# A change to a kernel

A Trainium2 kernel in raw Bass. Each change is traced through the code before it is run; then its result is given, and at the end why.

## The inputs

From the reference program:

~~~python
D_MODEL = 1024
BATCH = 1
SEQ = 1024
DEPTH = 2
DEC_BATCH = 8
DEC_SEQ = 4
PAST_LEN = 512
PAGE_SIZE = 128
N_MIXERS = 2
N_A_LAYERS = (DEPTH + 1) // 2
N_B_LAYERS = DEPTH // 2
N_HEADS = 8
HEAD_DIM = D_MODEL // N_HEADS
N_KV_HEADS = 2
GROUP = N_HEADS // N_KV_HEADS
IDX_HEADS = 8
IDX_DIM = 64
TOPK_MAX = 256
Q_BLOCK = 128
POOL_WINDOWS = (2, 4, 8, 16)
N_POOL_GROUPS = len(POOL_WINDOWS)
POOL_GROUP_DIM = D_MODEL // N_POOL_GROUPS
POOL_STATE = max(POOL_WINDOWS) - 1
D_FF = 4 * D_MODEL
RMS_EPS = 1e-6
Q_W = N_HEADS * HEAD_DIM
KV_W = N_KV_HEADS * HEAD_DIM
QI_W = IDX_HEADS * IDX_DIM
PROJ_SPLITS = (Q_W, Q_W + KV_W, Q_W + 2 * KV_W, Q_W + 2 * KV_W + QI_W, Q_W + 2 * KV_W + QI_W + IDX_DIM)
D_PROJ = Q_W + 2 * KV_W + QI_W + IDX_DIM + IDX_HEADS
kernel_name = 'dsa_pool_hybrid_step'
_drawn_inputs = setup_inputs
def setup_inputs(seed: int = 0) -> dict:
    key = jax.random.key(seed)
    ks = jax.random.split(key, 24)
    f32 = jnp.float32
    n_pages = PAST_LEN // PAGE_SIZE
    n_used = DEC_BATCH * n_pages
    n_pool = n_used + n_used // 4
    def nrm(k, shape, s):
        return jax.random.normal(k, shape, f32) * s
    page_table = jax.random.permutation(ks[6], n_pool)[:n_used].reshape(DEC_BATCH, n_pages).astype(jnp.int32)
    return {
        'x_prompt': nrm(ks[0], (BATCH, SEQ, D_MODEL), 1.0),
        'x_sample': nrm(ks[1], (DEC_BATCH, DEC_SEQ, D_MODEL), 1.0),
        'cache_k': nrm(ks[2], (N_A_LAYERS, n_pool, PAGE_SIZE, N_KV_HEADS, HEAD_DIM), 1.0),
        'cache_v': nrm(ks[3], (N_A_LAYERS, n_pool, PAGE_SIZE, N_KV_HEADS, HEAD_DIM), 1.0),
        'cache_kidx': nrm(ks[4], (N_A_LAYERS, n_pool, PAGE_SIZE, IDX_DIM), 1.0),
        'state_pool': nrm(ks[5], (N_B_LAYERS, DEC_BATCH, POOL_STATE, D_MODEL), 1.0),
        'page_table': page_table,
        'c_prompt': nrm(ks[7], (BATCH, D_MODEL), 1.0),
        'c_sample': nrm(ks[8], (DEC_BATCH, D_MODEL), 1.0),
        'norm_mix_g': 1.0 + nrm(ks[9], (DEPTH, D_MODEL), 0.05),
        'norm_ffn_g': 1.0 + nrm(ks[10], (DEPTH, D_MODEL), 0.05),
        'w_mod': nrm(ks[11], (DEPTH, D_MODEL, 6 * D_MODEL), 0.5 * D_MODEL ** -0.5),
        'b_mod': nrm(ks[12], (DEPTH, 6 * D_MODEL), 0.02),
        'dsa_w_in': nrm(ks[13], (N_A_LAYERS, D_MODEL, D_PROJ), D_MODEL ** -0.5),
        'dsa_w_o': nrm(ks[14], (N_A_LAYERS, N_HEADS * HEAD_DIM, D_MODEL), (N_HEADS * HEAD_DIM) ** -0.5),
        'pool_w': nrm(ks[15], (N_B_LAYERS, N_POOL_GROUPS, POOL_GROUP_DIM, POOL_GROUP_DIM), POOL_GROUP_DIM ** -0.5),
        'pool_scale': 1.0 + nrm(ks[16], (N_B_LAYERS, D_MODEL), 0.1),
        'w_up': nrm(ks[17], (DEPTH, D_MODEL, D_FF), D_MODEL ** -0.5),
        'w_down': nrm(ks[18], (DEPTH, D_FF, D_MODEL), D_FF ** -0.5),
        'final_norm_g': 1.0 + nrm(ks[19], (D_MODEL,), 0.05),
    }
def setup_inputs(seed=0):
    import zlib
    import numpy as np
    out = dict(_drawn_inputs(seed))
    spreads = {}
    factors = {}
    for name, (base, spread) in spreads.items():
        noise = np.random.default_rng([zlib.crc32(name.encode()), seed]).standard_normal(out[name].shape)
        drawn = base * np.exp(spread * noise) if base else spread * noise
        out[name] = __import__('jax').numpy.asarray(drawn.astype(out[name].dtype))
    for name, factor in factors.items():
        out[name] = (out[name] * factor).astype(out[name].dtype)
    return out
~~~

## The kernel

This version passes the check below. Parts that the changes do not touch are left out, as marked.

~~~python
from contextlib import ExitStack
import numpy as np
import concourse.bass as bass
from concourse import mybir
ALU = mybir.AluOpType
ACT = mybir.ActivationFunctionType
F32 = mybir.dt.float32
F32R = mybir.dt.float32r
I32 = mybir.dt.int32
D = 1024
SEQ = 1024
NB = 8
DT = 4
# ... lines 14 to 23 left out
PS = 15
QW, KW, IW = HEADS * HD, KV * HD, IH * ID
EPS = 1e-6
P = 128
KT8 = D // P
NS = NB * DT
ROWS = SEQ + NS
NC = 3
CW = ROWS // NC
LASTP = SEQ - 2 * CW
TILES = SEQ // P
NVEC = 6 * KT8
UNIT = KT8 * P
SL = PAST + DT
SAMPLE_K = min(TOPK, SL // 4)
SC_ATT = HD ** -0.5
SC_IDX = ID ** -0.5
# ... lines 41 to 51 left out
SR = 4
# ... lines 53 to 56 left out
U_O = U_IN + N_IN
U_POOL = U_O + 16
G_IN = 0
G_O = G_IN + 3 * N_IN
G_POOL = G_O + 24
# ... lines 62 to 71 left out
C_ID, C_CM, C_ONE, C_EH, C_SEL, C_RB, C_CMS, C_INV = 0, 128, 256, 260, 388, 452, 708, 712
# ... lines 73 to 76 left out
BW = P + 16
B_G, B_0, B_S, B_N = 0, 4 * BW, 8 * BW, 8 * BW + 4 * NS
# ... lines 79 to 110 left out
        for first, count in ((B_G, w), (B_0, np.minimum(w, np.arange(BW) + 1))):
# ... lines 112 to 118 left out
def hybrid_step(nc, x_prompt, x_sample, cache_k, cache_v, cache_kidx, state_pool, page_table, c_prompt, c_sample,
# ... lines 120 to 122 left out
    with ctx:
        top = [(nc.sbuf_base + 63) // 64 * 64]
        def at(name, shape, dt, offset):
            assert offset + 4 * int(np.prod(shape[1:])) <= nc.sbuf_usable_end, name
            return nc.alloc_sbuf_tensor_at(name, shape, dt, offset=offset)
# ... lines 128 to 131 left out
        def region(start):
            here = [start]
            def put(name, shape, dt=F32):
                offset = here[0]
                here[0] = (offset + 4 * int(np.prod(shape[1:])) + 31) // 32 * 32
                return at(name, shape, dt, offset)
            return put
        cst = sb("cst", [P, C_ALL])
        mod = sb("mod", [P, 2, NVEC, 9])
# ... lines 141 to 148 left out
        x = sb("x", [P, KT8, ROWS])
        wraw = sb("wraw", [P, 2, UNIT])
        whi = sb("whi", [P, 2, UNIT], F32R)
        wlo = sb("wlo", [P, 2, UNIT], F32R)
        r1 = top[0]
        hhi = sb("hhi", [P, KT8, ROWS], F32R)
        hlo = sb("hlo", [P, KT8, ROWS], F32R)
        s1 = top[0]
        qt = sb("qt", [P, HEADS, ROWS])
        kt = sb("kt", [P, KV, ROWS])
        vr = sb("vr", [P, TILES + 1, KW])
        qi = sb("qi", [P, IH // 2, ROWS])
        kiwi = top[0]
        ki2 = sb("ki2", [P, ROWS])
        wi = sb("wi", [P, ROWS])
        vt = at("vt", [P, KV, ROWS], F32, kiwi)
        put = region(r1)
        mraw = put("mraw", [P, 4, KT8, 256])
        xrow = put("xrow", [P, 4, D])
        sqx = put("sqx", [P, 2, KT8, P])
        vrow = put("vrow", [P, 2, P])
        crow = put("crow", [9, D])
        cexp = put("cexp", [P, KT8 * 9])
        csum = put("csum", [P, KT8 * 9])
        crec = put("crec", [P, KT8 * 9])
# ... lines 174 to 181 stand in the diff
        diag = put("diag", [P, TILES + 1, P])
# ... lines 183 to 195 stand in the diff
        ops = x.manual_sbuf_range[1]
        put = region(xb)
        c1, c5, u2 = (put(name, [P, H2]) for name in ("c1", "c5", "u2"))
        sp7 = put("sp7", [P, 7, H2])
        b12 = put("b12", [P, H2])
        put = region(xb)
        raw_a11, raw_a21, raw_a22, raw_a11_0 = (put(name, [P, KH, KH * P]) for name in (
            "raw_a11", "raw_a21", "raw_a22", "raw_a11_0"))
        assert b12.manual_sbuf_range[1] <= raw_a11_0.manual_sbuf_range[0] and raw_a11_0.manual_sbuf_range[1] <= ops
        OPB = 4 * KH * H2
        o32 = [at(f"o32_{i}", [P, KH, H2], F32, ops + 2 * OPB * i) for i in range(7)]
        olo = [at(f"olo_{i}", [P, KH, H2], F32R, ops + 2 * OPB * i) for i in range(7)]
        ohi = [at(f"ohi_{i}", [P, KH, H2], F32R, ops + 2 * OPB * i + OPB) for i in range(7)]
        out7 = [at(f"out7_{i}", [P, KH, H2], F32, ops + OPB * (6 + i)) for i in range(7)]
        raw_a21_0 = at("raw_a21_0", [P, KH, KH * P], F32, ops + OPB * (6 + 3))
        raw_a22_0 = at("raw_a22_0", [P, KH, KH * P], F32, ops + OPB * (6 + 4))
        raw_a12 = at("raw_a12", [P, KH, KH * P], F32, ops + OPB * 13)
        sq2 = at("sq2", [P, 4, H2], F32, ops + OPB * 13)
        x12 = at("x12", [P, KH, H2], F32, ops + OPB * 13)
        x11 = at("x11", [P, KH, H2], F32, ops + OPB * 4)
        x21 = at("x21", [P, KH, H2], F32, ops + OPB * 12)
        put = region(ops + OPB * 3)
# ... lines 218 to 220 left out
        assert norm2[3].manual_sbuf_range[1] <= ops + OPB * 4
        rb = ops + OPB * 14
        WB = 4 * KH * P
        def ring_base(i):
            return rb + 2 * WB * (i if i < 4 else i + 4 if i < 8 else 15 - i)
        r32 = [at(f"r32_{i}", [P, KH, P], F32, ring_base(i)) for i in range(12)]
        rlo = [at(f"rlo_{i}", [P, KH, P], F32R, ring_base(i)) for i in range(12)]
        rhi = [at(f"rhi_{i}", [P, KH, P], F32R, ring_base(i) + WB) for i in range(12)]
        x22 = at("x22", [P, KH, H2], F32, ring_base(6))
        d_base = [rb + 8 * WB, rb, rb + 16 * WB]
        d32 = [at(f"d32_{i}", [P, KH, KH * P], F32, d_base[i]) for i in range(3)]
        dlo = [at(f"dlo_{i}", [P, KH, KH * P], F32R, d_base[i]) for i in range(3)]
        dhi = [at(f"dhi_{i}", [P, KH, KH * P], F32R, d_base[i] + 4 * WB) for i in range(3)]
        acc2 = at("acc2", [P, 2, H2], F32, rb)
        gated2 = at("gated2", [P, KT8, NS], F32, rb + 24 * WB)
        put = region(r1)
        yrow = put("yrow", [P, 4, D])
        put = region(x.manual_sbuf_range[0])
# ... lines 239 to 253 left out
        put = region(s1)
# ... lines 255 to 257 left out
        put = region(s1)
# ... lines 259 to 268 left out
        put = region(qi.manual_sbuf_range[0])
# ... lines 270 to 272 left out
        put = region(r1)
# ... lines 274 to 280 left out
        put = region(kts.manual_sbuf_range[0])
# ... lines 282 to 285 left out
        put = region(r1)
# ... lines 287 to 291 left out
        def bank(i):
            return pair[i // 2][:, i % 2, :]
        def wide(i):
            return pair[i][:, :, :].rearrange("p a b -> p (a b)")
        ident = cst[:, C_ID:C_ID + P]
# ... lines 297 to 303 left out
        def sem(name):
            return ctx.enter_context(nc.semaphore(name))
# ... lines 306 to 313 left out
        hi_ready, lo_ready = sem("hi_ready"), sem("lo_ready")
        down_ready, down_empty = sem("down_ready"), sem("down_empty")
# ... lines 316 to 319 left out
        t_ready, hh_ready, hs_done, hf_ready = sem("t_ready"), sem("hh_ready"), sem("hs_done"), sem("hf_ready")
        vchain, pchain = sem("vchain"), sem("pchain")
# ... lines 322 to 334 left out
        vpg_in = [sem(f"vpg_in{i}") for i in range(NB)]
# ... lines 336 to 338 left out
        kts_t, kts_done, sqk_done = sem("kts_t"), sem("kts_done"), sem("sqk_done")
        sneg_done, sexp_done, sp_done = sem("sneg_done"), sem("sexp_done"), sem("sp_done")
        spt_t, spt_done, spv_done = sem("spt_t"), sem("spt_done"), sem("spv_done")
        srows_done, sres_t = sem("srows_done"), sem("sres_t")
        lg_ready, lg_relu, lg_used = sem("lg_ready"), sem("lg_relu"), sem("lg_used")
        qk_ready, neg_done, exp_done, rec_done, prob_done = (sem(n) for n in (
            "qk_ready", "neg_done", "exp_done", "rec_done", "prob_done"))
        p_t, p_copied, pv_ready, pv_empty = sem("p_t"), sem("p_copied"), sem("pv_ready"), sem("pv_empty")
# ... lines 347 to 353 stand in the diff
        y_t, y_copied = sem("y_t"), sem("y_copied")
        yst = [sem(f"yst{i}") for i in range(4)]
        y_scaled = sem("y_scaled")
        counts = {"v": 0, "p": 0}
        def signalled(ins, key, signal):
            counts[key] += 1
            ins.then_inc(signal, 1)
            return counts[key]
        def chain(eng, ins, key, signal):
            eng.wait_ge(signal, signalled(ins, key, signal))
# ... lines 364 to 379 left out
        M_PROJ, M_INDEX, M_SELECT = 12, 8, 18
# ... lines 381 to 391 left out
        def mod_product(pe, out, weights, ks=range(KT8)):
# ... lines 393 to 420 left out
        def raw_count(u):
            return 16 * (u // 2 + 1)
        def load_unit(sp, u, dst, src, first=False):
            if not first:
                sp.wait_ge(hi_ready, u - 1)
                sp.wait_ge(lo_ready, u - 1)
# ... lines 427 to 429 left out
        def split_unit_hi(act, u, slot, landed, free):
            act.wait_ge(raw_in[slot], landed)
            if free is not None:
                act.wait_ge(*free)
            act.activation(whi[:, slot, :], wraw[:, slot, :], ACT.Copy).then_inc(hi_ready, 1)
        def split_unit_lo(pool, u, slot):
            pool.wait_ge(hi_ready, u + 1)
            pool.tensor_tensor(wlo[:, slot, :], wraw[:, slot, :], whi[:, slot, :], ALU.subtract).then_inc(lo_ready, 1)
# ... lines 438 to 447 left out
        def products(pe, out, slot, w, cols, ks, hi, lo, c, ready=None):
            wh = whi[:, slot, :].rearrange("p (k c) -> p k c", c=w)
            wl = wlo[:, slot, :].rearrange("p (k c) -> p k c", c=w)
            r = slice(c * CW, (c + 1) * CW)
            for n, (kw, kr) in enumerate(ks):
                if ready is not None:
                    ready(c, kr)
                a, b = wh[:, kw, cols], wl[:, kw, cols]
                pe.matmul(out, a, hi[:, kr, r], start=(n == 0), stop=False)
                pe.matmul(out, a, lo[:, kr, r], start=False, stop=False)
                last = pe.matmul(out, b, hi[:, kr, r], start=False, stop=(n == len(ks) - 1))
            return last
        def residual(dve, g, c, d, layer, gate, ps=None):
            dve.wait_ge(down_ready, g + 1)
            dve.wait_ge(down_empty, g)
            ps = bank(3 + c) if ps is None else ps
            n = CW if c < 2 else LASTP
            xs = x[:, d, c * CW:c * CW + n]
            ins = dve.scalar_tensor_tensor(out=xs, in0=ps[:, 0:n], scalar=mod[:, layer, gate + d, 0:1], in1=xs,
                                           op0=ALU.mult, op1=ALU.add)
            if c == 2:
                tmp = small[:, 32:64]
                dve.tensor_tensor(tmp.rearrange("p (b t) -> p b t", t=DT),
                                  ps[:, LASTP:CW].rearrange("p (b t) -> p b t", t=DT),
                                  mod[:, layer, gate + d, 1:9].unsqueeze(2).to_broadcast([P, NB, DT]),
                                  ALU.mult).then_inc(gated, 1)
                return True
            ins.then_inc(down_empty, 1)
            return False
        def residual_end(dve, gate_count, d):
            dve.wait_ge(gated, gate_count)
            xs = x[:, d, SEQ:ROWS]
            dve.tensor_tensor(xs, xs, small[:, 32:64], ALU.add).then_inc(down_empty, 1)
# ... lines 481 to 487 left out
        def square(act, n, d, c):
            src = x[:, d, c * CW:(c + 1) * CW]
            if d == 0:
                act.activation(acc[:, c, :], src, ACT.Square).then_inc(acc_first, 1)
                return
            i = sq_place(n, d, c)
            if i >= 4:
                act.wait_ge(sq_used, i - 3)
            act.activation(sq[:, i % 4, :], src, ACT.Square).then_inc(sq_ready, 1)
# ... lines 497 to 511 left out
        def norm_tensor(pe, n):
            for t, r in enumerate(ROW0):
                if n:
                    pe.wait_ge(sq_used, sq_place(n, KT8 - 1, (r + P - 1) // CW) + 1)
# ... lines 516 to 549 left out
        def sample_scaled(dve, n, layer, shift, dst):
            four = lambda a: a.rearrange("p k (b t) -> p k b t", t=DT)
            chain(dve, dve.tensor_tensor(ts[:], x[:, :, SEQ:ROWS], roots(dve, n, SEQ, ROWS).unsqueeze(1)
                                         .to_broadcast([P, KT8, NS]), ALU.mult), "v", vchain)
            for t in range(DT):
                src = four(ts[:])[:, :, :, t]
                ins = dve.tensor_tensor(src, src, mod[:, layer, shift + 8:shift + 16, 1:9], ALU.mult)
            chain(dve, ins, "v", vchain)
            for t in range(DT):
                ins = dve.tensor_tensor(four(dst)[:, :, :, t], four(ts[:])[:, :, :, t],
                                        mod[:, layer, shift:shift + 8, 1:9], ALU.add)
            return ins
# ... lines 562 to 568 left out
        def shifted(act, i, layer, shift, dst):
            c, d = divmod(i, KT8)
            w = CW if c < 2 else LASTP
            return act.activation(dst[:, d, c * CW:c * CW + w], tt[:, i % 4, 0:w], ACT.Identity,
                                  bias=mod[:, layer, shift + d, 0:1])
        def split_rows_scalar(act, n, layer, shift):
            for i in range(24):
                if i == 16:
                    act.wait_ge(t_ready, 17)
                    act.activation(hhi[:, :, SEQ:ROWS], ts[:], ACT.Copy).then_inc(hh_ready, 1)
                act.wait_ge(t_ready, i + 1 + i // 16)
                shifted(act, i, layer, shift, hhi).then_inc(hh_ready, 1)
        def split_rows_vector(dve, n, layer, shift):
            def lower(i):
                c, d = divmod(i, KT8)
                w = CW if c < 2 else LASTP
                r = slice(c * CW, c * CW + w)
                dve.wait_ge(hh_ready, i + 1 + i // 16)
                dve.scalar_tensor_tensor(out=hlo[:, d, r], in0=tt[:, i % 4, 0:w],
                                         scalar=mod[:, layer, shift + d, 0:1], in1=hhi[:, d, r],
                                         op0=ALU.add, op1=ALU.subtract).then_inc(lo_done, 1)
            norm_diagonals(dve, n)
            for i in range(24):
                if i == 16:
                    sample_scaled(dve, n, layer, shift, ts[:]).then_inc(t_ready, 1)
                    dve.wait_ge(hh_ready, 17)
                    dve.tensor_tensor(hlo[:, :, SEQ:ROWS], ts[:], hhi[:, :, SEQ:ROWS],
                                      ALU.subtract).then_inc(hs_done, 1)
                if i >= 4:
                    dve.wait_ge(lo_done, i - 3)
                scaled(dve, n, i, layer, shift).then_inc(t_ready, 1)
# ... lines 600 to 606 left out
        with nc.Block() as block:
# ... lines 608 to 680 left out
            def _(act):
                act.wait_ge(crow_t, 1)
                act.activation(cexp[:], bank(6)[:, 0:72], ACT.Exp, scale=-1.0).then_inc(cexp_done, 1)
                for i in range(TILES + 1):
                    act.wait_ge(xt_ready, i + 1)
                    n = P if i < TILES else NS
                    act.activation(x[:, :, i * P:i * P + n],
                                   wide(i % 2).rearrange("p (k c) -> p k c", k=KT8)[:, :, 0:n],
                                   ACT.Copy).then_inc(xt_done, 1)
# ... lines 690 to 726 left out
        with nc.Block() as block:
            @block.sync
            def _(sp):
# ... lines 730 to 742 left out
                sp.wait_ge(down_empty, G_IN + 3 * (U_KIWI + 1))
# ... lines 744 to 752 left out
            def _(act):
# ... lines 754 to 756 left out
                def rows_of_v(s):
                    act.wait_ge(vt_t, s + 1)
                    g, i = divmod(s, 2)
                    if s < 4:
                        act.activation(vr[:, 4 * i:4 * i + 4, g * P:(g + 1) * P],
                                       bank(6 + s % 2).rearrange("p (i c) -> p i c", i=4), ACT.Copy).then_inc(vr_done, 1)
                    else:
                        g = s - 4
                        act.activation(vr[0:NS, TILES, g * P:(g + 1) * P], bank(6 + s % 2)[0:NS, 0:P],
                                       ACT.Copy).then_inc(vr_done, 1)
                act.dma_start(y_prompt[0].rearrange("(k p) c -> p k c", p=P), x[:, :, 0:SEQ]).then_inc(x_out, 16)
                act.dma_start(spill_s, x[:, :, SEQ:ROWS]).then_inc(x_out, 16)
# ... lines 769 to 785 left out
            def _(pe):
                def rows_of_v(s):
                    pe.wait_ge(down_empty, 6)
# ... lines 789 to 799 left out
                pe.wait_ge(hi_ready, 2)
                pe.wait_ge(lo_ready, 2)
                for u, c in FIRST:
                    products(pe, turn_bank(u, c)[:, 0:CW], u, P, slice(0, P), [(k, k) for k in range(KT8)],
                             hhi, hlo, c, ready=norm_rows(pe)).then_inc(down_ready, 1)
# ... lines 805 to 808 left out
                for u in range(2, U_Q):
# ... lines 810 to 812 left out
                    for c in range(NC):
# ... lines 814 to 818 left out
                        if n is not None:
                            weights = mod1_landed(pe, n)
# ... lines 821 to 869 left out
        with nc.Block() as block:
# ... lines 871 to 918 left out
            def _(pe):
# ... lines 920 to 952 left out
                def mod_half(m, half):
                    if half == 0 and m >= 2:
                        pe.wait_ge(mod_done, MI + m - 1)
                    weights = mod1_landed(pe, M_PROJ + m)
# ... lines 957 to 994 left out
            def _(act):
                def upper(j):
                    s, t = j % 2, IDX_TILES[j]
                    if j >= 2:
                        act.wait_ge(lg_ready, last_logit[t - 2] + 1)
                        act.wait_ge(q_moved[s], 32 * (j // 2))
                    r = slice(t * P, (t + 1) * P)
                    act.activation(qa[0:ID, s], qi[0:ID, :, r], ACT.Copy).then_inc(q_upper, 1)
                    act.activation(moved[ID:P, s], qi[ID:P, :, r], ACT.Copy).then_inc(q_upper, 1)
# ... lines 1004 to 1032 left out
                for g in range(2):
                    act.activation(ssm0[:, g, 0:PAST], bank(2 + 2 * g), ACT.Relu, scale=SC_IDX)
                    act.activation(ssm0[:, g, PAST:SL], bank(3)[:, DT * g:DT * (g + 1)], ACT.Relu,
                                   scale=SC_IDX).then_inc(srelu_done, 1)
# ... lines 1037 to 1119 left out
        with nc.Block() as block:
# ... lines 1121 to 1142 left out
            def _(pe):
# ... lines 1144 to 1183 left out
                for n in range(BITS):
# ... lines 1185 to 1187 left out
                    if n < M_EARLY:
                        weights = mod1_landed(pe, M_PROJ + M_INDEX + n)
# ... lines 1190 to 1196 left out
                for b in range(NB + 1):
                    sample(b)
                    if b in LATE_STEP:
                        n = LATE_STEP[b]
                        weights = mod1_landed(pe, M_PROJ + M_INDEX + n)
# ... lines 1202 to 1382 left out
        with nc.Block() as block:
# ... lines 1384 to 1387 left out
            def _(pe):
# ... lines 1389 to 1391 left out
                def step(n):
                    weights = mod1_landed(pe, M_PROJ + M_INDEX + M_SELECT + n)
# ... lines 1394 to 1511 left out
        with nc.Block() as block:
# ... lines 1513 to 1561 left out
            def _(act):
# ... lines 1563 to 1574 left out
                for n in range(N + AHEAD):
                    if n >= AHEAD:
                        copies(n - AHEAD)
                    if n < N:
                        L = P * (qk_list[n][0] + 1)
                        act.wait_ge(neg_done, n + 1)
                        act.activation(ss[:, n % SR, 0:L], ss[:, n % SR, 0:L], ACT.Exp,
                                       bias=small[:, 4 + n % SR:5 + n % SR],
                                       scale=SC_ATT, accum_out=small[:, 8 + n % SR:9 + n % SR]).then_inc(exp_done, 1)
# ... lines 1584 to 1679 left out
        with nc.Block() as block:
# ... lines 1681 to 1715 left out
            def _(pe):
                def row_parts(c, k):
                    pe.wait_ge(vlo, KT8 * c + k + 1)
                for p, (d, c) in enumerate(O_TURN):
# ... lines 1720 to 1725 left out
                    products(pe, o_bank(p)[:, 0:CW], u % 2, P, slice(0, P), [(k, k) for k in range(KT8)],
                             hhi, hlo, c, ready=row_parts if d < 2 else None).then_inc(down_ready, 1)
                norm_tensor(pe, 1)
            @block.vector
            def _(dve):
                def add_up(p):
                    d, c = O_TURN[p]
                    if residual(dve, G_O + p, c, d, 0, 16, o_bank(p)):
                        residual_end(dve, d + 1, d)
# ... lines 1735 to 1742 left out
        def mlp_block(layer):
# ... lines 1744 to 1788 left out
            with nc.Block() as block:
# ... lines 1790 to 1920 left out
                def _(act):
# ... lines 1922 to 2053 left out
                    for i, (t, h) in enumerate(SQUARES):
# ... lines 2055 to 2065 left out
                        if n_out == 4 and (t, 1 - h) in SQUARES[:i]:
                            act.wait_ge(*past(sq2_first, 2))
                            act.wait_ge(*past(sq2_ready, ring_place(i) + 1 if i not in FIRSTS else ring_place(i)))
                            act.activation(x[:, t, :], x[:, t, :], ACT.Copy,
                                           scale=gains[:, 32 + t:33 + t]).then_inc(hf_ready, 1)
                @block.gpsimd
                def _(pool):
                    for g in range(GROUPS):
# ... lines 2074 to 2077 left out
                        for pos in (FIRST_POS, SECOND_LO, range(7))[min(g, 2)]:
# ... lines 2079 to 2084 left out
                            pool.tensor_tensor(rlo[s][:], r32[s][:], rhi[s][:], ALU.subtract).then_inc(u_wlo, 1)
                    for v in range(UNITS):
# ... lines 2087 to 2091 left out
                        for mp in range(KH):
                            c = slice(mp * P, (mp + 1) * P)
                            pool.tensor_tensor(dlo[v % 3][:, :, c], src[:, :, c], dhi[v % 3][:, :, c],
                                               ALU.subtract).then_inc(d_wlo, 1)
# ... lines 2096 to 2106 left out
                def _(pe):
# ... lines 2108 to 2166 left out
                    for u in range(UNITS):
                        for mp in range(KH):
# ... lines 2169 to 2184 left out
                            product(pair[n % 4], dhi[u % 3], dlo[u % 3], ohi[oslot(u)], olo[oslot(u)],
                                    slice(mp * P, (mp + 1) * P), True).then_inc(d_mm, 1)
# ... lines 2187 to 2202 left out
                def _(dve):
                    def weight_sums(g):
# ... lines 2205 to 2217 left out
                        dve.tensor_tensor(s2, s1, a11, ALU.subtract).then_inc(a_sum, 1)
                        if g == 1:
                            dve.wait_ge(*past(a_sum, 1))
                            dve.tensor_tensor(a21, a11, a21, ALU.subtract).then_inc(a_sum, 1)
                            return
                        weight_sum_4(g)
                        dve.tensor_tensor(a21, a11, a21, ALU.subtract).then_inc(a_sum, 1)
                    def weight_sum_4(g):
# ... lines 2226 to 2230 left out
                        dve.tensor_tensor(s4, a12, s2, ALU.subtract).then_inc(a_sum, 1)
                    def scaled(i):
                        half, k, dst = SCALED[i // 4]
                        k += i % 4
                        lo, hi = (0, H2) if half == 0 else (H2, SEQ)
# ... lines 2236 to 2239 left out
                    def samples():
                        four = lambda a: a.rearrange("p k (b t) -> p k b t", t=DT)
# ... lines 2242 to 2255 left out
                    def tile_lower(i):
                        pos = (O_B11, O_B21)[i // 4]
                        dve.wait_ge(*past(x_hi, i + 1))
                        dve.tensor_tensor(olo[pos][:, i % 4, :], SCALED[i // 4][2][:, i % 4, :], ohi[pos][:, i % 4, :],
                                          ALU.subtract).then_inc(x_lo, 1)
                    def x_lower(pos, src, ready):
                        dve.wait_ge(*past(x_hi, ready))
                        dve.tensor_tensor(olo[pos][:], src[:], ohi[pos][:], ALU.subtract).then_inc(x_lo, 1)
                    def x_sum(dst, a, b):
                        dve.tensor_tensor(dst[:], a[:], b[:], ALU.subtract).then_inc(x_t, 1)
# ... lines 2266 to 2280 left out
                    def hidden_sums(g):
# ... lines 2282 to 2285 left out
                        dve.tensor_tensor(t3, b22, b12[:], ALU.subtract).then_inc(h_t, 1)
                        dve.wait_ge(*past(h_done, 4 * g + 3))
                        dve.wait_ge(*past(sp_st[D_P5], 16 * g))
                        dve.tensor_tensor(t1, b12[:], b11, ALU.subtract).then_inc(h_t, 1)
                        dve.wait_ge(*past(h_t, 4 * g + 2))
                        dve.wait_ge(*past(sp_st[D_P6], 16 * g))
                        dve.tensor_tensor(t2, b22, t1, ALU.subtract).then_inc(h_t, 1)
# ... lines 2293 to 2298 left out
                    def down_sum3(kb):
# ... lines 2300 to 2306 left out
                        dve.tensor_tensor(d32[v % 3][:], raw11(kb)[:], raw21(kb)[:], ALU.subtract).then_inc(d_sum, 1)
# ... lines 2308 to 2310 left out
                    def down_sum2(kb):
# ... lines 2312 to 2317 left out
                        dve.tensor_tensor(d32[v % 3][:], raw21(kb)[:], raw11(kb)[:], ALU.subtract).then_inc(d_sum, 1)
                    def down_sum4(kb):
# ... lines 2320 to 2323 left out
                        dve.tensor_tensor(raw11(kb)[:], raw_a12[:], d32[v % 3][:], ALU.subtract).then_inc(d_sum, 1)
                    def operand_lo(v):
# ... lines 2326 to 2329 left out
                        dve.tensor_tensor(olo[s][:], o32[s][:], ohi[s][:], ALU.subtract).then_inc(d_olo, 1)
# ... lines 2331 to 2355 left out
                    def sample_ends(d, src):
                        four = lambda a: a.rearrange("p k (b t) -> p k b t", t=DT)
# ... lines 2358 to 2364 left out
                    def last_p5(mp):
                        add_gated(KH + mp, slice(H2, SEQ), out7[D_P5][:, mp, 0:SEQ - H2]).then_inc(x_final, 1)
                    def last_p3(mp):
                        add_gated(mp, slice(H2, SEQ), out7[D_P3][:, mp, 0:SEQ - H2]).then_inc(x_final, 1)
# ... lines 2369 to 2487 left out
                    for mp in range(KH):
# ... lines 2489 to 2493 left out
                        add_gated(KH + mp, slice(0, H2), out7[D_P4][:, mp, :]).then_inc(x_final, 1)
                        add_gated(mp, slice(0, H2), out7[D_P2][:, mp, :]).then_inc(d_pre, 1)
                    dve.wait_ge(*past(d_read, KH * (u + 1)))
                    sample_ends(0, out7[D_P3])
                    for mp in range(KH):
                        last_p3(mp)
                        if mp:
                            last_p2(mp - 1)
                    last_p2(KH - 1)
# ... lines 2503 to 2510 stand in the diff
                sp.dma_start(pool_s[0][:, 0:PS - DT, :], state_pool[0][:, DT:PS, :]).then_inc(pool_st, 16)
                sp.wait_ge(hs_in, 1)
                for b in range(NB):
                    sp.dma_start(pool_s[0, b, PS - DT:PS, :], hrow_s[b * DT:(b + 1) * DT, :]).then_inc(pool_st, 16)
                sp.wait_ge(pstate_done, 1)
                sp.dma_start(pool_p[0, 0], hrow_p[:]).then_inc(out_st, 16)
# ... lines 2517 to 2564 stand in the diff
                for a in range(2):
                    split_unit_lo(pool, U_POOL + a, (U_POOL + a) % 2)
                for d in range(1, KT8):
# ... lines 2568 to 2595 stand in the diff
                            pe.matmul(o[:, 512:512 + BW - P], h, band[:, first + P:first + BW], start=True, stop=False,
                                      skip_group_check=True)
                    ins.then_inc(band_mm, 1)
                def sample_windows():
                    pe.wait_ge(hs_in, 1)
                    pe.wait_ge(srow_in, 16)
                    pe.wait_ge(band_in, 16)
                    for d in range(KT8):
                        o = bank(4)[:, d * NS:(d + 1) * NS]
                        g = NS * (d // 2)
                        pe.matmul(o, srow[:, d * P:(d + 1) * P], band[0:NB * PS, B_S + g:B_S + g + NS], start=True,
                                  stop=False)
# ... lines 2608 to 2687 stand in the diff
        def turned(i):
            return wide(1 + i % 3)
        def row_part(i):
            return slice(0, P) if i < TILES else slice(P - NS, P)
        with nc.Block() as block:
            @block.tensor
            def _(pe):
                pe.wait_ge(hf_ready, 2 * KT8)
                for i in range(TILES + 1):
                    if i >= 3:
                        pe.wait_ge((y_copied, y_scaled)[(i - 3) % 2], (i - 3) // 2 + 1)
                    for k in range(KT8):
                        ins = pe.transpose(turned(i)[:, k * P:(k + 1) * P], x[:, k, ROW0[i]:ROW0[i] + P], ident)
                    ins.then_inc(y_t, 1)
            @block.vector
            def _(dve):
                dve.wait_ge(stat_mm, 5)
                chain(dve, dve.tensor_scalar(nv[:], stat(slice(0, TILES + 1)), EPS, None, ALU.add), "v", vchain)
                dve.reciprocal(nr[:], nv[:]).then_inc(nr_ready, 1)
                dve.wait_ge(ny_ready, 5)
                chain(dve, dve.tensor_tensor(nr[:], ny[:], ny[:], ALU.mult), "v", vchain)
                chain(dve, dve.scalar_tensor_tensor(out=nr[:], in0=nr[:], scalar=-0.5, in1=nv[:], op0=ALU.mult,
                                                    op1=ALU.mult), "v", vchain)
# ... lines 2711 to 2721 left out
            def _(act):
                norm_root(act, 4)
                act.wait_ge(diag_ready, 5)
                for i in range(0, TILES + 1, 2):
# ... lines 2726 to 2729 left out
                    act.activation(yrow[r, i % YR, :], turned(i)[r, :], ACT.Copy,
                                   scale=nz[r, i:i + 1]).then_inc(y_copied, 1)
# ... lines 2732 to 2780 left out
~~~

## The check

Each version is built for the chip and then run in the instruction-level simulator with its race detector on. The run must end, and the outputs must be finite and agree with the reference within bounds. A version can fail by a data race, a semaphore race, a deadlock, NaN or inf, wrong values, a read of memory that it has not written, or a refusal by the build. The simulator fills memory that was never written with NaN and refuses most reads of bytes that still belong to an earlier tile. The race detector takes semaphore waits and drains, with what follows from them, as order. Queue order serves between TensorE's matmuls and transposes, except in the row-tile case below; on another engine it does not order a compute instruction's write after an earlier compute instruction's read, whatever the distance. It also counts as data races, when nothing orders them, two engines on one PSUM bank and 32-partition quadrant, reads included; two matmuls from different row tiles of one tiling mode into one bank and quadrant; and two Pool instructions in which different Q7 cores both read or both write the same 16 partitions, the cores being counted from each operand's start partition. A wait on an engine's compute instruction covers its earlier compute instructions. Most reads of SBUF or PSUM bytes last written under another tensor's name are refused, padding included.

## Change 1, to the kernel above

~~~diff
--- before.py
+++ after.py
@@ -174,8 +174,10 @@
         mrow = put("mrow", [P, 2, 256])
         assert mrow.manual_sbuf_range[1] <= s1
         put = region(s1)
-        hf = put("hf", [P, KT8, ROWS])
-        n1 = hf.manual_sbuf_range[1]
+        NG = KT8 // 2
+        mrows = put("mrows", [P, NG, TILES, 2 * P])
+        n1 = mrows.manual_sbuf_range[0] + 4 * KT8 * ROWS
+        assert mrows.manual_sbuf_range[1] <= n1
         sq = put("sq", [P, 4, CW])
         acc = put("acc", [P, NC, CW])
         nv, nr, ny, nz = (put(name, [P, TILES + 1]) for name in ("nv", "nr", "ny", "nz"))
@@ -183,13 +185,13 @@
         tt = put("tt", [P, 4, CW])
         ts = put("ts", [P, KT8, NS])
         h1 = ts.manual_sbuf_range[1]
-        hrow = at("hrow", [P, 2, SEQ], F32, h1)
         put = region(h1 + 8 * CW * NC)
         band = put("band", [P, B_ALL])
-        hrow_p = at("hrow_p", [PS, D], F32, hrow.manual_sbuf_range[0])
+        hrow_p = at("hrow_p", [PS, D], F32, h1)
         srow = put("srow", [NB * PS, D])
-        hrow_s = at("hrow_s", [P, D], F32, hlo.manual_sbuf_range[0] + 7 * 4 * ROWS)
-        root_sb = at("root_sb", [P, SEQ], F32, hlo.manual_sbuf_range[0] + 5 * 4 * ROWS)
+        hrow_s = at("hrow_s", [P, D], F32, h1 + 4 * D)
+        root_sb = at("root_sb", [P, SEQ], F32, h1)
+        ends = at("ends", [P, KT8, PS + NS], F32, srow.manual_sbuf_range[1])
         tt2 = at("tt2", [P, 2, SEQ], F32, diag.manual_sbuf_range[0])
         assert tt2.manual_sbuf_range[1] <= tt.manual_sbuf_range[1]
         xb = x.manual_sbuf_range[0]
@@ -347,7 +349,8 @@
         split_hi, vlo, gated, lo_done = sem("split_hi"), sem("vlo"), sem("gated"), sem("lo_done")
         root_copied, hs_ready, hs_t, hs_in = sem("root_copied"), sem("hs_ready"), sem("hs_t"), sem("hs_in")
         hs_zero = sem("hs_zero")
-        hd_t, hd_in, band_mm, pooled_hi = sem("hd_t"), sem("hd_in"), sem("band_mm"), sem("pooled_hi")
+        mixed_mm, mixed_in, band_mm, rows_hi = sem("mixed_mm"), sem("mixed_in"), sem("band_mm"), sem("rows_hi")
+        rows_lo, smixed_mm = sem("rows_lo"), sem("smixed_mm")
         sband_mm, spooled_hi, spooled_lo = sem("sband_mm"), sem("spooled_hi"), sem("spooled_lo")
         srow_in, band_in, pstate_t, pstate_done = sem("srow_in"), sem("band_in"), sem("pstate_t"), sem("pstate_done")
         pool_st = sem("pool_st")
@@ -2503,8 +2506,9 @@
         mlp_block(0)
         def pooled_in(d):
             return wide(3 if d % 2 == 0 else 1)
-        def mixed_in(d, c):
-            return bank(4 + (3 * d + c) % 2)
+        MIX_BANKS = (0, 1, 5)
+        def mix_bank(n):
+            return bank(MIX_BANKS[n % 3])
         with nc.Block() as block:
             @block.sync
             def _(sp):
@@ -2517,48 +2521,64 @@
                 sp.wait_ge(pool_st, 16 * (NB + 1))
                 sp.wait_ge(out_st, 32)
                 sp.wait_ge(hf_ready, KT8)
-                sp.wait_ge(band_mm, KT8)
+                sp.wait_ge(rows_lo, KT8)
+                sp.wait_ge(sband_mm, 1)
                 load_first(sp, 1)
             @block.scalar
             def _(act):
-                def rows_in(d):
-                    act.wait_ge(hd_t, d + 1)
-                    if d >= 2:
-                        act.wait_ge(band_mm, d - 1)
-                    act.activation(hrow[:, d % 2, :], wide(0), ACT.Copy).then_inc(hd_in, 1)
                 def upper(d):
-                    act.wait_ge(band_mm, d + 1)
-                    act.activation(hhi[:, d, 0:SEQ], pooled_in(d), ACT.Copy).then_inc(pooled_hi, 1)
+                    bias = mod[:, 1, d:d + 1, 0]
+                    act.wait_ge(t_ready, 25 + d + 1)
+                    act.activation(hhi[:, d, 0:SEQ], tt2[:, d % 2, :], ACT.Identity, bias=bias).then_inc(rows_hi, 1)
+                    act.activation(ends[:, d, 0:PS], tt2[:, d % 2, SEQ - PS:SEQ], ACT.Identity,
+                                   bias=bias).then_inc(hf_ready, 1)
+                def mixed_copy(n):
+                    act.wait_ge(mixed_mm, n + 1)
+                    act.activation(mrows[:, n // 4, 2 * (n % 4):2 * (n % 4) + 2, :],
+                                   mix_bank(n).rearrange("p (r c) -> p r c", r=2), ACT.Copy).then_inc(mixed_in, 1)
+                def squares(d):
+                    act.wait_ge(down_empty, G_POOL + d + 1)
+                    for c in range(NC):
+                        square(act, 3, d, c)
+                for a in range(2):
+                    u = U_POOL + a
+                    split_unit_hi(act, u, u % 2, raw_count(u), (down_ready, G_POOL))
                 norm_root(act, 2)
                 act.wait_ge(root_mm, 3 * (TILES + 1))
                 act.activation(root_sb[:], wide(3), ACT.Copy).then_inc(root_copied, 1)
-                for s in range(KT8 + 5):
-                    if s < KT8:
-                        act.wait_ge(t_ready, 25 + s + 1)
-                        act.activation(hf[:, s, 0:SEQ], tt2[:, s % 2, :], ACT.Identity,
-                                       bias=mod[:, 1, s:s + 1, 0]).then_inc(hf_ready, 1)
-                    if s == 1:
-                        act.wait_ge(hs_t, 1)
-                        act.wait_ge(hs_zero, 1)
-                        act.activation(hrow_s[0:NS, :], wide(1)[0:NS, :], ACT.Copy).then_inc(hs_in, 1)
-                    if s in (2, 3):
-                        u = U_POOL + s - 2
-                        split_unit_hi(act, u, u % 2, raw_count(u), (down_ready, G_POOL))
-                    if s == 3:
-                        act.wait_ge(sband_mm, 1)
-                        act.activation(hhi[:, :, SEQ:ROWS], bank(4)[:, 0:KT8 * NS].rearrange("p (k c) -> p k c", k=KT8),
-                                       ACT.Copy).then_inc(spooled_hi, 1)
-                    if 1 <= s <= KT8:
-                        rows_in(s - 1)
-                    if 2 <= s < KT8 + 2:
-                        upper(s - 2)
-                    if s == KT8 + 2:
-                        act.wait_ge(pstate_t, 1)
-                        act.activation(hrow_p[:], wide(0)[0:PS, :], ACT.Copy).then_inc(pstate_done, 1)
-                    if s >= 5:
-                        for c in range(NC):
-                            act.wait_ge(down_empty, G_POOL + 3 * (s - 5) + c + 1)
-                            square(act, 3, s - 5, c)
+                for g in range(2):
+                    upper(2 * g)
+                    if g:
+                        for n in range(2):
+                            mixed_copy(n)
+                    upper(2 * g + 1)
+                for n in range(2, 4):
+                    mixed_copy(n)
+                act.wait_ge(hs_t, 1)
+                act.wait_ge(hs_zero, 1)
+                act.activation(hrow_s[0:NS, :], wide(1)[0:NS, :], ACT.Copy).then_inc(hs_in, 1)
+                upper(4)
+                for n in range(4, 8):
+                    mixed_copy(n)
+                act.wait_ge(sband_mm, 1)
+                act.activation(hhi[:, :, SEQ:ROWS], bank(4)[:, 0:KT8 * NS].rearrange("p (k c) -> p k c", k=KT8),
+                               ACT.Copy).then_inc(spooled_hi, 1)
+                upper(5)
+                squares(0)
+                for g in range(2, NG):
+                    upper(2 * g + 2) if g == 2 else None
+                    for n in range(4 * g, 4 * g + 2):
+                        mixed_copy(n)
+                    squares(2 * g - 3)
+                    upper(7) if g == 2 else None
+                    for n in range(4 * g + 2, 4 * g + 4):
+                        mixed_copy(n)
+                    squares(2 * g - 2)
+                squares(5)
+                act.wait_ge(pstate_t, 1)
+                act.activation(hrow_p[:], wide(0)[0:PS, :], ACT.Copy).then_inc(pstate_done, 1)
+                for d in range(6, KT8):
+                    squares(d)
             @block.gpsimd
             def _(pool):
                 pool.memset(hrow_s[:], 0.0).then_inc(hs_zero, 1)
@@ -2568,28 +2588,46 @@
                     add_squares(pool, 3, d)
             @block.tensor
             def _(pe):
-                def rows_of(d):
-                    pe.wait_ge(hf_ready, d + 1)
-                    if d >= 1:
-                        pe.wait_ge(hd_in, d)
-                    for i in range(TILES):
-                        ins = pe.transpose(wide(0)[:, i * P:(i + 1) * P], hf[:, d, i * P:(i + 1) * P], ident)
-                    ins.then_inc(hd_t, 1)
+                def weights(g):
+                    slot = (U_POOL + g // 2) % 2
+                    first = (g % 2) * 2 * 256
+                    return [[w[:, slot, first + 256 * k:first + 256 * k + 256] for k in range(2)] for w in (whi, wlo)]
+                def mixed(g):
+                    hi, lo = weights(g)
+                    pe.wait_ge(hi_ready, U_POOL + g // 2 + 1)
+                    pe.wait_ge(lo_ready, U_POOL + g // 2 + 1)
+                    pe.wait_ge(rows_hi, 2 * g + 2)
+                    pe.wait_ge(rows_lo, 2 * g + 2)
+                    for n in range(4 * g, 4 * g + 4):
+                        if n == 2:
+                            pe.wait_ge(hs_ready, 1)
+                        if n >= 3:
+                            pe.wait_ge(mixed_in, n - 2)
+                        for r in range(2):
+                            o = mix_bank(n)[:, r * 256:(r + 1) * 256]
+                            rows = slice((2 * (n % 4) + r) * P, (2 * (n % 4) + r + 1) * P)
+                            for k in range(2):
+                                a, b = hhi[:, 2 * g + k, rows], hlo[:, 2 * g + k, rows]
+                                pe.matmul(o, a, hi[k], start=k == 0, stop=False)
+                                pe.matmul(o, a, lo[k], start=False, stop=False)
+                                ins = pe.matmul(o, b, hi[k], start=False, stop=k == 1)
+                        ins.then_inc(mixed_mm, 1)
                 def windows(d):
-                    pe.wait_ge(hd_in, d + 1)
                     if d == 0:
                         pe.wait_ge(band_in, 16)
                         pe.wait_ge(root_copied, 1)
                     elif d == 1:
                         pe.wait_ge(hs_in, 1)
                     else:
-                        pe.wait_ge(pooled_hi, d - 1)
-                        pe.wait_ge(vlo, 24 + d - 1)
+                        pe.wait_ge(down_empty, G_POOL + d - 1)
                     o = pooled_in(d)
+                    g, m = divmod(d, 2)
                     for i in range(TILES):
-                        first = (B_0 if i == 0 else B_G) + BW * (d // 2)
+                        if m == 0 and i % 2 == 0:
+                            pe.wait_ge(mixed_in, 4 * g + i // 2 + 1)
+                        first = (B_0 if i == 0 else B_G) + BW * g
                         n = BW if i % 4 < 3 else P
-                        h = hrow[:, d % 2, i * P:(i + 1) * P]
+                        h = mrows[:, g, i, m * P:(m + 1) * P]
                         ins = pe.matmul(o[:, i * P:i * P + n], h, band[:, first:first + n], start=(i == 0),
                                         stop=(i % 4 == 3), skip_group_check=True)
                         if i == 3:
@@ -2608,80 +2646,90 @@
                         ins = pe.matmul(o, hrow_s[:, d * P:(d + 1) * P], band[:, B_N + g:B_N + g + NS], start=False,
                                         stop=True)
                     ins.then_inc(sband_mm, 1)
-                def mixed(d):
-                    a = d // 4
-                    u = U_POOL + a
-                    if d % 4 == 0:
-                        pe.wait_ge(hi_ready, u + 1)
-                        pe.wait_ge(lo_ready, u + 1)
-                    if d % 2 == 0:
-                        pe.wait_ge(vlo, 24 + d + 2)
-                    if d == 0:
-                        pe.wait_ge(spooled_lo, 1)
-                    gl, m = divmod(d - 4 * a, 2)
-                    for c in range(NC):
-                        pe.wait_ge(down_empty, G_POOL + 3 * d + c - 1)
-                        products(pe, mixed_in(d, c)[:, 0:CW], u % 2, 256, slice(m * P, (m + 1) * P),
-                                 [(2 * gl + k, d // 2 * 2 + k) for k in range(2)], hhi, hlo,
-                                 c).then_inc(down_ready, 1)
+                def sample_mixed():
+                    pe.wait_ge(spooled_hi, 1)
+                    pe.wait_ge(spooled_lo, 1)
+                    for d in range(KT8):
+                        g, m = divmod(d, 2)
+                        hi, lo = weights(g)
+                        o = bank(4)[:, (KT8 + d) * NS:(KT8 + d + 1) * NS]
+                        c = slice(m * P, (m + 1) * P)
+                        for k in range(2):
+                            a, b = hhi[:, 2 * g + k, SEQ:ROWS], hlo[:, 2 * g + k, SEQ:ROWS]
+                            pe.matmul(o, hi[k][:, c], a, start=k == 0, stop=False)
+                            pe.matmul(o, hi[k][:, c], b, start=False, stop=False)
+                            ins = pe.matmul(o, lo[k][:, c], a, start=False, stop=k == 1)
+                    ins.then_inc(smixed_mm, 1)
                 norm_spread(pe, 2)
-                rows_of(0)
+                mixed(0)
+                pe.wait_ge(root_copied, 1)
                 pe.wait_ge(hs_ready, 1)
                 for k in range(KT8):
-                    ins = pe.transpose(wide(1)[0:NS, k * P:(k + 1) * P], hf[:, k, SEQ:ROWS], ident)
+                    ins = pe.transpose(wide(1)[0:NS, k * P:(k + 1) * P], ends[:, k, PS:PS + NS], ident)
                 ins.then_inc(hs_t, 1)
-                for d in range(KT8):
-                    if d + 1 < KT8:
-                        rows_of(d + 1)
+                mixed(1)
+                sample_windows()
+                windows(0)
+                sample_mixed()
+                windows(1)
+                mixed(2)
+                windows(2)
+                windows(3)
+                mixed(3)
+                windows(4)
+                pe.wait_ge(mixed_in, 4 * NG)
+                pe.wait_ge(hf_ready, KT8)
+                for k in range(KT8):
+                    ins = pe.transpose(wide(0)[0:PS, k * P:(k + 1) * P], ends[:, k, 0:PS], ident)
+                ins.then_inc(pstate_t, 1)
+                for d in range(5, KT8):
                     windows(d)
-                    if d == 0:
-                        sample_windows()
-                    if d == KT8 - 1:
-                        pe.wait_ge(hd_in, KT8)
-                        for k in range(KT8):
-                            ins = pe.transpose(wide(0)[0:PS, k * P:(k + 1) * P], hf[:, k, SEQ - PS:SEQ], ident)
-                        ins.then_inc(pstate_t, 1)
-                    if d >= 2:
-                        mixed(d - 2)
-                mixed(KT8 - 2)
-                mixed(KT8 - 1)
                 norm_tensor(pe, 3)
             @block.vector
             def _(dve):
                 def lower(d):
-                    dve.wait_ge(pooled_hi, d + 1)
-                    dve.tensor_tensor(hlo[:, d, 0:SEQ], pooled_in(d), hhi[:, d, 0:SEQ], ALU.subtract).then_inc(vlo, 1)
+                    dve.wait_ge(rows_hi, d + 1)
+                    dve.scalar_tensor_tensor(out=hlo[:, d, 0:SEQ], in0=tt2[:, d % 2, :], scalar=mod[:, 1, d, 0:1],
+                                             in1=hhi[:, d, 0:SEQ], op0=ALU.add, op1=ALU.subtract).then_inc(rows_lo, 1)
                 def add_up(d):
-                    for c in range(NC):
-                        if residual(dve, G_POOL + 3 * d + c, c, d, 1, 16, mixed_in(d, c)):
-                            residual_end(dve, KT8 + d + 1, d)
+                    dve.wait_ge(band_mm, d + 1)
+                    a = x[:, d, 0:SEQ]
+                    dve.scalar_tensor_tensor(out=a, in0=pooled_in(d), scalar=mod[:, 1, 16 + d, 0:1], in1=a,
+                                             op0=ALU.mult, op1=ALU.add).then_inc(down_empty, 1)
+                def samples_up():
+                    four = lambda a: a.rearrange("p k (b t) -> p k b t", t=DT)
+                    dve.wait_ge(smixed_mm, 1)
+                    ps = bank(4)[:, KT8 * NS:2 * KT8 * NS].rearrange("p (k c) -> p k c", k=KT8)
+                    for t in range(DT):
+                        ins = dve.tensor_tensor(four(gated2[:])[:, :, :, t], four(ps)[:, :, :, t],
+                                                mod[:, 1, 16:16 + KT8, 1:9], ALU.mult)
+                    chain(dve, ins, "v", vchain)
+                    a = x[:, :, SEQ:ROWS]
+                    dve.tensor_tensor(a, a, gated2[:], ALU.add).then_inc(gated, 1)
                 def scale(d):
                     if d >= 2:
                         dve.wait_ge(hf_ready, d - 1)
+                        dve.wait_ge(rows_lo, d - 1)
                     dve.scalar_tensor_tensor(out=tt2[:, d % 2, :], in0=x[:, d, 0:SEQ], scalar=mod[:, 1, 8 + d, 0:1],
                                              in1=root_sb[:], op0=ALU.mult, op1=ALU.mult).then_inc(t_ready, 1)
                 norm_diagonals(dve, 2)
                 dve.wait_ge(root_copied, 1)
                 scale(0)
-                sample_scaled(dve, 2, 1, 0, hf[:, :, SEQ:ROWS]).then_inc(hs_ready, 1)
                 scale(1)
-                for s in range(1, KT8 + 2):
-                    if s + 1 < KT8:
-                        scale(s + 1)
-                    if s == KT8 - 1:
-                        dve.wait_ge(hf_ready, KT8)
-                    if s == KT8 + 1:
-                        dve.wait_ge(pool_st, 16 * (NB + 1))
-                        dve.wait_ge(sband_mm, 1)
-                    if s == 3:
+                lower(0)
+                lower(1)
+                sample_scaled(dve, 2, 1, 0, ends[:, :, PS:PS + NS]).then_inc(hs_ready, 1)
+                for d in range(2, KT8, 2):
+                    scale(d)
+                    scale(d + 1)
+                    lower(d)
+                    lower(d + 1)
+                    if d == 4:
                         dve.wait_ge(spooled_hi, 1)
                         dve.tensor_tensor(hlo[:, :, SEQ:ROWS], bank(4)[:, 0:KT8 * NS].rearrange("p (k c) -> p k c", k=KT8),
                                           hhi[:, :, SEQ:ROWS], ALU.subtract).then_inc(spooled_lo, 1)
-                    if 2 <= s:
-                        lower(s - 2)
-                    if s >= 4:
-                        add_up(s - 4)
-                for d in range(KT8 - 2, KT8):
+                samples_up()
+                for d in range(KT8):
                     add_up(d)
         mlp_block(1)
         YR = 4
~~~

### Trace

**Step 1. Hunks in order.**
- SBUF: `hf` becomes `mrows` [P,4,8,256], with `n1` kept at the same address. `hrow` is removed. `hrow_p` and `root_sb` go to `h1`, `hrow_s` to `h1 + 4*D`, and `ends` [P,8,47] follows `srow`.
- Semaphores: `hd_t`, `hd_in`, `pooled_hi` go; `mixed_mm`, `mixed_in`, `rows_hi`, `rows_lo`, `smixed_mm` come.
- `mixed_in(d, c)` on banks 4/5 becomes `mix_bank(n)` on banks 0, 1, 5.
- Sync: the wait `band_mm, KT8` before `load_first` becomes `rows_lo, KT8` and `sband_mm, 1`.
- ScalarE: new order of `upper`, `mixed_copy`, `squares`. `split_unit_hi` moves to the top.
- TensorE: mixing comes before windows; `sample_mixed` uses columns 256..511 of bank 4; the state transposes read `ends`.
- VectorE: `lower` works from `tt2`, `add_up` from `pooled_in`, `samples_up` is new, and all `add_up` calls move behind the loop.

**Step 2. Space and overlaps.** `mrows` is 4*8*256*4 = 32768 bytes against 4*8*1056 = 33792, so the assert holds. From `h1`: `root_sb` takes 0..4096, `hrow_s` 4096..8192, and `band` starts at 8448. `hrow_p` shares bytes with `root_sb`. It is written after `pstate_t`, whose transposes wait for `hf_ready, KT8`; that needs `upper(7)`, which waited for `t_ready` 33, the last read of `root_sb`. No overlap in time. `ends` takes 8*47*4 = 1504 bytes after `srow`; columns 0..14 are written by `upper`, columns 15..46 by `sample_scaled`, both under that name before the transposes.

**Step 3. Are the mixing arithmetic and operands right?** For g = 1, `first` = 512, so k = 0, 1 take columns 512..767 and 768..1023 of unit slot `U_POOL % 2`. The old code used chunks `2 * gl + k` = 2, 3: the same bytes. The products are hhi*whi, hhi*wlo, hlo*whi, in F32R, with a 256-column output at half a bank. The r = 1 `start` clears the bank's written bits, but the r = 0 group is already complete and, by the Trainium skill's PSUM page, its data stays. Windows applied after a linear mix give the same result. `mrows[:, g, i, m*P:...]` matches d = 2g + m.

**Step 4. Mix bank reuse.** n = 3 returns to bank 0 and waits for `mixed_in` 1 (copy 0). n = 7 returns to bank 1 and waits for 5, which is copy 4, also bank 1. n = 15 is bank 0 and waits for 13, copy 12, bank 0. The counts agree. n = 2 first uses bank 5 after `hs_ready`, when the sample roots have been read; where those roots lie is left out.

**Step 5. ScalarE and VectorE, first trips.** VectorE runs `scale(0)`, `scale(1)`, `lower(0)`, `lower(1)` and `sample_scaled`; ScalarE supplies `rows_hi` 1 and 2 through `upper(0)` and `upper(1)`. `scale(2)` waits for `hf_ready` 1 and `rows_lo` 1, so both readers of `tt2` slot 0 are finished. ScalarE then runs `upper(2)`, copies 0 and 1, and `upper(3)`. Copies 0 and 1 need `mixed_mm` 2, which TensorE reaches before its `hs_ready` wait at n = 2. `lower(3)` gets `rows_hi` 4. Progress continues.

**Step 6. Middle trip, d = 4.** TensorE finishes `mixed(0)`, the sample transposes, `mixed(1)`, `sample_windows` and `windows(0)`. ScalarE does `hs_in`, `upper(4)`, copies 4..7, `spooled_hi` and `upper(5)`, giving `rows_hi` = 6. VectorE does `scale(4)`, `scale(5)`, `lower(4)`, `lower(5)` (which needs 6), then `spooled_lo`. `sample_mixed` is released. Everything through here is satisfiable.

**Step 7. Last trip, d = 6: can ScalarE reach `upper(6)`?** After `upper(5)` the ScalarE program calls `squares(0)`, whose first line is `act.wait_ge(down_empty, G_POOL + d + 1)`, that is G_POOL + 1. `upper(6)` is issued only afterwards, as `upper(2 * g + 2) if g == 2`.

In this block `down_empty` is incremented only by `add_up`. VectorE issues `add_up(0)` after `for d in range(2, KT8, 2)` and `samples_up()`. Its d = 6 trip runs `scale(6)` (`hf_ready` 5, `rows_lo` 5: met) and `scale(7)` (6 and 6: met). Then `lower(6)` executes `dve.wait_ge(rows_hi, 7)`. `rows_hi` stands at 6, and the seventh increment belongs to `upper(6)`.

So ScalarE waits for `add_up(0)`, which sits behind `lower(6)`, which waits for `upper(6)`, which sits behind ScalarE's own wait. The Trainium skill's PSUM page calls the ScalarE and VectorE queues strict FIFO, so neither can pass its wait.

**Step 8. Might `down_empty` already exceed G_POOL?** `G_POOL = G_O + 24` counts the 24 residual steps of the output projection, one increment each. The old block used G_POOL as its base: `residual` waited for `down_empty, g`, and `square` for the residual just added. An excess from `mlp_block(0)` would have let those squares run ahead of the residual write, a race in a version that passes. The value on entry is therefore G_POOL. Nothing breaks the cycle.

**Step 9. Does another engine rescue it?** TensorE reaches `windows(1)` and then `mixed(2)`, where `rows_hi` 6 and `rows_lo` 6 are present. Its n = 11 needs `mixed_in` 9, but ScalarE has made only 8 copies, so TensorE stalls too. Pool waits for squares, Sync for `pstate_done`. No other writer of `rows_hi` or `down_empty` appears in the block.

**Step 10. The weaker wait before `load_first`.** Sync no longer waits for `band_mm` 8, while `windows(5)` to `windows(7)` still read `band` and `mrows`. Whether `load_first` writes those bytes depends on lines left out. It lies beyond `pstate_done`, which the stalled run never reaches.

**Step 11. Earlier faults?** `windows(0)` writes banks 6/7 after `root_copied`; `windows(1)` writes banks 2/3 after `hs_in`. In bank 4, VectorE's read waits for `spooled_hi` and TensorE's second use for `spooled_lo`. `hrow_s` is zeroed before `hs_zero` releases its copy. None of these fails ahead of the stall.

**Step 12. Weighing.** The cycle of step 7 holds on every schedule and comes before the possible overlap of step 10. The forecast is a hang in the pooling block, with ScalarE at `squares(0)` and VectorE at `lower(6)`.

Verdict before the run: it deadlocks (chance of passing: 3 in 100).

### Result

The version failed with a data race.

~~~text
RaceCondition: Single-core race (core 0)
READ(wlo_66) without proper synchronization with prior op WRITE(wlo_66) which is Pool instruction #431, but this READ is only synchronized with Pool instructions through #430.
Prior Instruction I-19435 :  PL TensorTensor wait:S[hi_ready]>=35 out=[dt.float32r@wlo_66_set:[[2048, 128], [1, 1024]]] in=[dt.float32@wraw_64_set:[[2048, 128], [1, 1024]], dt.float32r@whi_65_set:[[2048, 128], [1, 1024]]] op=AluOpType.subtract  update:S[lo_ready]++1
Current Instruction I-19693 :  PE Matmult out=[dt.float32@pair2_set+384:[[1024, 128], [1, 32]]] in=[dt.float32r@hhi_67_set+5248:[[8448, 128], [1, 32]], dt.float32r@wlo_66_set:[[2048, 128], [1, 128]]] start_tensor_calc=False stop_tensor_calc=False tile_size=(128, 128) tile_position=(0, 0) 
~~~

## Trying a fix

The TensorE read of `wlo` is covered by Pool instructions only through #430, while #431 writes that slot after `hi_ready` 35. Output offset 384 is (8 + 4) * 32, and `hhi` offset 5248 is 4 * 1056 + 1024: `sample_mixed` at d = 4, g = 2, k = 0. Its weights belong to unit `U_POOL + 1`, but only `mixed(0)` and `mixed(1)` have waited, for `lo_ready` at `U_POOL + 1`; `mixed(2)` waits later. The new early `sample_mixed` needs `lo_ready` at `U_POOL + 2`. `spooled_hi` already covers both upper splits. The race stopped the run before the cycle of step 7, which stands: `squares(0)` precedes `upper(6)`, and `upper(7)` follows `squares(1)`. Both must precede `squares(0)`. Moving them on ScalarE keeps VectorE's order intact.

~~~diff
--- before.py
+++ after.py
@@ -2565,11 +2565,11 @@
                                ACT.Copy).then_inc(spooled_hi, 1)
                 upper(5)
+                upper(6)
+                upper(7)
                 squares(0)
                 for g in range(2, NG):
-                    upper(2 * g + 2) if g == 2 else None
                     for n in range(4 * g, 4 * g + 2):
                         mixed_copy(n)
                     squares(2 * g - 3)
-                    upper(7) if g == 2 else None
                     for n in range(4 * g + 2, 4 * g + 4):
                         mixed_copy(n)
@@ -2650,4 +2650,5 @@
                     pe.wait_ge(spooled_hi, 1)
                     pe.wait_ge(spooled_lo, 1)
+                    pe.wait_ge(lo_ready, U_POOL + 2)
                     for d in range(KT8):
                         g, m = divmod(d, 2)
~~~

The added wait covers both lower splits, and Pool needs nothing from `sample_mixed` to finish them. With all eight `upper` calls ahead of `squares(0)`, VectorE reaches `samples_up` and `add_up(0)`. Copies 8 and 9 still precede `squares(1)`, so `mixed(2)` gets its `mixed_in` 9 and `windows(2)` can follow. The main risk is step 10: `load_first` may write bytes of `band` or `mrows` that the last windows still read. Chance of passing: 62 in 100.

The patched version passed the check.

The pass confirms the two changes together; no run tested either alone, and the patched version was not run on a chip. The `lo_ready` wait cures the race, and the moved `upper` calls remove the cycle. Given up: `sample_mixed` may no longer overlap Pool's second lower split, `squares(0)` now waits behind `upper(6)` and `upper(7)`, and copies 8 and 9 and `squares(1)`, which already followed `upper(6)`, now wait behind `upper(7)` too. The forecast's `load_first` overlap was a guess at left-out lines; the run reported none.

## Why change 1 failed

The deciding rule is in the check and message. The Trainium skill's architecture page says engines synchronise only through semaphores, so a late Pool subtract would corrupt the product on a chip too. `spooled_lo` comes from VectorE. In the printed lines its chain covers Pool's memset and, through `sband_mm` and the wait in `mixed(0)`, the lower split of unit `U_POOL`, but not that of unit `U_POOL + 1`. Before the change, `mixed(d)` waited for `lo_ready` at `u + 1` when `d % 4 == 0`, ahead of samples and rows alike.

The trace in hindsight. The forecast in step 12 and the verdict named a hang, and the run ended in a data race. Step 6 holds in what it says, that the waits up to `sample_mixed` can be met, but it did not ask whether they covered the operands. Step 3 worked out the slot for g = 1 only, and step 11 closed bank 4 and `hrow_s` without looking at the weights. Setting `hi, lo = weights(g)` at d = 4 beside `pe.wait_ge(lo_ready, U_POOL + g // 2 + 1)` in `mixed(1)` would have shown the missing order.

The cycle of step 7 stands in the printed code of the change, given the entry value of `down_empty` that step 8 infers with the lines of `mlp_block` left out. No run shows the cycle, because the race is reported first. TensorE issues `sample_mixed()` before `windows(1)` and `mixed(2)`, where step 9 lets it stall. The ranking in step 12 weighed only step 10 against the cycle.

To carry over. When a change moves work ahead of waits that used to come before it, evaluate every operand's slot over the full range of the moved work, and check for each that a wait already passed on that engine covers its last writer, high and low parts separately because different engines write them.
